# Transformer layer: gated convolution, attention and grouped mixture-of-experts feed-forward

A Trainium2 kernel in raw Bass, and a series of changes to it. Each change is traced through the code, then its result is given.

Five engines run separate instruction streams that are ordered only by semaphores. The sync queue streams weight chunks into three `wbuf` tensors, the tensor engine projects into PSUM banks 0 to 3, and the scalar engine copies each bank out and raises `proj_sb`. The vector engine then runs the gated convolution under `u_ready` and `cchain`, normalises queries and keys, and copies attention and router results out of PSUM. An expert loop of up to `NSTEP` = 40 trips, cut short at run time by `s < n`, computes 64 rows per step, and the scalar queue stores them from `ystage` into `slots_dram` under `ye_out`. After the last store gpsimd gathers two rows per token into `got`, and the vector engine adds them to `x3` with the gates.

## The inputs

The reference program's inputs, by name, type and shape:

~~~text
x_prompt: float32 [1, 256, 2048]
x_sample: float32 [8, 4, 2048]
state_conv: float32 [1, 8, 30, 1024]
cache_k: float32 [1, 8, 128, 2, 128]
cache_v: float32 [1, 8, 128, 2, 128]
norm1_g: float32 [1, 2048]
w_in: float32 [1, 2048, 3584]
conv_w: float32 [1, 31, 1024]
conv_b: float32 [1, 1024]
conv_norm_g: float32 [1, 1024]
conv_norm_b: float32 [1, 1024]
q_norm_g: float32 [1, 128]
k_norm_g: float32 [1, 128]
attn_sinks: float32 [1, 8]
w_out: float32 [1, 2048, 2048]
norm2_g: float32 [1, 2048]
w_router_group: float32 [1, 2048, 4]
b_router_group: float32 [1, 4]
w_router_expert: float32 [1, 2048, 32]
b_router_expert: float32 [1, 32]
w1: float32 [1, 32, 2048, 512]
w3: float32 [1, 32, 2048, 512]
w2: float32 [1, 32, 512, 2048]
~~~

## The kernel

This version passes the check below. Parts that the changes do not touch are left out, as marked.

~~~python
from contextlib import ExitStack
import concourse.bass as bass
import numpy as np
from concourse import mybir
F32 = mybir.dt.float32
I32 = mybir.dt.int32
U32 = mybir.dt.uint32
ALU = mybir.AluOpType
ACT = mybir.ActivationFunctionType
AX = mybir.AxisListType
P = 128
D = 2048
KT = D // P
DC = 1024
CJ = DC // P
CW = 31
PAST = CW - 1
NH, NKV, HD = 8, 2, 128
GQA = NH // NKV
W = 128
TP = 256
NB, TB = 8, 4
TS = NB * TB
T = TP + TS
TILES = [(0, P), (P, P), (TP, TS)]
NG, EG = 4, 8
NE = NG * EG
DE = 512
NA = 2 * T
BLK = 64
NSTEP = NE + NA // BLK - 1
XW = NA + BLK
GC = 512
CK = 4
NCH = KT // CK
EPS = 1e-6
SCALE = 1.0 / float(np.sqrt(HD))
MASKED = -1e30
NKS = NKV * W + NKV * TS
# ... lines 40 to 65 left out
C_ID, C_ONE, C_TRI = 0, P, 2 * P
C_ROW = 3 * P
C_COL = C_ROW + NA
C_HSEL = C_COL + 1
C_SIZE = C_HSEL + NH
CA_SIZE = NH * 2 * P + 2 * NKS
def hybrid_layer(nc, x_prompt, x_sample, state_conv, cache_k, cache_v, norm1_g, w_in, conv_w, conv_b,
# ... lines 73 to 76 left out
    with ExitStack() as ctx:
        def sem(name):
            return ctx.enter_context(nc.semaphore(name))
        def sb(name, n, dt=F32):
            return ctx.enter_context(nc.sbuf_tensor(name, [P, n], dt))
        wbuf = [sb(f"wbuf{b}", KT * GC) for b in range(3)]
        x_sb = sb("x_sb", 3 * D)
        cst = sb("cst", C_SIZE)
        small = sb("small", 32 + CJ * CW + NH)
        gains = sb("gains", 2 * KT)
        wr = sb("wr", KT * (NG + NE))
        rbias = sb("rbias", NG + NE)
        misc = sb("misc", 200)
        ktok_all = sb("ktok", 2 * NKV * HD)[:, :]
        ktok = ktok_all.rearrange("p (i c) -> p i c", i=2)
        ui = sb("ui", 64, U32)
        steps_i = sb("steps_i", 2 * 64 + 1, I32)
        R_SIZE = 2 * KT * T + (NH + NKV) * T + CJ * (PAST + TP) + CJ * NB * (PAST + TB) + 8 * T + NKV * T
        reg = sb("reg", R_SIZE)
        def view(t, at, *dims):
            n = int(np.prod(dims))
            v = t[:, at:at + n]
            if len(dims) == 1:
                return v
            names = "abc"[:len(dims)]
            return v.rearrange(f"p ({' '.join(names)}) -> p {' '.join(names)}", **dict(zip(names, dims)))
# ... lines 103 to 134 left out
        PT = view(reg, o, 2, 512)
# ... lines 136 to 167 left out
        def part(*dims):
            at[0] += int(np.prod(dims))
            assert rt0 + at[0] <= R_SIZE
            return view(reg, rt0 + at[0] - int(np.prod(dims)), *dims)
# ... lines 172 to 182 left out
        bank = [ctx.enter_context(nc.psum_tensor(f"bank{b}", [P, 512], F32)) for b in range(8)]
        slots_dram = nc.dram_tensor("expert_rows", [NSTEP * BLK, D], F32, kind="Internal").ap()
        def bk(b, *dims, at=0):
            return view(bank[b], at, *dims)
        consts_in, x_in, g_in, rows_in, state_in, kc_in, vc_in, bias_in, wr_in, x_again, outs = (
            sem(n) for n in ("consts_in", "x_in", "g_in", "rows_in", "state_in", "kc_in", "vc_in",
                             "bias_in", "wr_in", "x_again", "outs"))
        w_in_sem = [[sem(f"w_landed{b}{c}") for c in range(NCH)] for b in range(3)]
        w_free = [[sem(f"w_free{b}{c}") for c in range(NCH - 1)] for b in range(3)]
        pool_set, zero_set, rows_zero = sem("pool_set"), sem("zero_set"), sem("rows_zero")
        x_ms, x_rstd, xn_ready = sem("x_ms"), sem("x_rstd"), sem("xn_ready")
        small_ps, small_sb = sem("small_ps"), sem("small_sb")
        nT_ps, nT_sb, st_ps, st_sb = sem("nT_ps"), sem("nT_sb"), sem("st_ps"), sem("st_sb")
        kc_ps, kc_sb = sem("kc_ps"), sem("kc_sb")
        proj_ps, proj_sb, g_sb, u_ready = sem("proj_ps"), sem("proj_sb"), sem("g_sb"), sem("u_ready")
        conv_done = sem("conv_done")
        sq_done, ss_ps, rt_done, qk_ready = sem("sq_done"), sem("ss_ps"), sem("rt_done"), sem("qk_ready")
        tok_ps, tok_sb, utok_ps, utok_sb = sem("tok_ps"), sem("tok_sb"), sem("utok_ps"), sem("utok_sb")
        s_ps, s_sb, s_max, p_exp, p_ready = sem("s_ps"), sem("s_sb"), sem("s_max"), sem("p_exp"), sem("p_ready")
        pt_ps, pt_sb, o_ps, o_sb = sem("pt_ps"), sem("pt_sb"), sem("o_ps"), sem("o_sb")
        ln_ps, ln_sq, ln_rt, ln_n, mix_ready = sem("ln_ps"), sem("ln_sq"), sem("ln_rt"), sem("ln_n"), sem("mix_ready")
        y_ps, yT_sb, yt_ps, x1_part = sem("y_ps"), sem("yT_sb"), sem("yt_ps"), sem("x1_part")
        h2_ms, h2_rt, h2_rec, h2_ready = sem("h2_ms"), sem("h2_rt"), sem("h2_rec"), sem("h2_ready")
        h2T_ps, h2T_sb, lg_ps, r_sub, r_exp = sem("h2T_ps"), sem("h2T_sb"), sem("lg_ps"), sem("r_sub"), sem("r_exp")
# ... lines 207 to 216 left out
        def step_count(eng):
            return eng.value_load(steps_i[0:1, 128:129], min_val=1, max_val=NSTEP)
        @block.sync
        def _(sp):
            def group(b, src, first):
                for c in range(NCH):
                    sp.dma_start(view(wbuf[b], c * CK * GC, CK, GC), src(c, first)).then_inc(w_in_sem[b][c], 16)
            def in_cols(c, first):
                return w_in.rearrange("(p k) n -> p k n", k=KT)[:, CK * c:CK * c + CK, bass.ds(first, GC)]
            def out_cols(c, first):
                return w_out.rearrange("(k p) n -> p k n", p=P)[:, CK * c:CK * c + CK, bass.ds(first, GC)]
            for i in range(2):
                for b in range(3):
                    if i:
                        sp.wait_ge(proj_ps, 4 * b + 4)
                    group(b, in_cols, i * GC + 1024 * b)
                if i == 0:
                    sp.wait_ge(zero_set, 1)
                    zero = ktok_all.unsqueeze(1).to_broadcast([P, D // GC, GC])
                    for a in range(NSTEP * BLK // P):
                        sp.dma_start(slots_dram[P * a:P * a + P, :].rearrange("p (r c) -> p r c", c=GC), zero
                                     ).then_inc(rows_zero, 16)
            sp.wait_ge(proj_ps, 16)
            group(0, in_cols, 3072)
            for b in (1, 2):
                sp.wait_ge(proj_ps, 16 + 4 * b)
                group(b, out_cols, GC * (b - 1))
            def expert(b, e, free):
                for c in range(NCH):
                    free(c)
                    if b < 2:
                        src = (w1, w3)[b][bass.ds(e, 1)].rearrange("o (p k) n -> p (o k n)", k=KT)
                        src = src[:, CK * GC * c:CK * GC * c + CK * GC]
                    else:
                        src = w2[bass.ds(e, 1)].rearrange("o (c p) n -> p (o c) n", p=P)[:, c, :]
                    sp.dma_start(view(wbuf[b], c * CK * GC, CK * GC), src).then_inc(w_in_sem[b][c], 16)
            sp.wait_ge(proj_ps, 28)
            expert(0, 0, lambda c: None)
            for b in (1, 2):
                sp.wait_ge(y_ps, 4 * b)
                group(b, out_cols, GC * (b + 1))
            for b in (1, 2):
                sp.wait_ge(y_ps, 8 + 4 * b)
                expert(b, 0, lambda c: None)
            sp.wait_ge(steps_ready, 1)
            n = step_count(sp)
            with sp.Fori(1, NSTEP) as s:
                with sp.If(s < n):
                    e = sp.value_load(steps_i[0:1, bass.ds(s, 1)], min_val=0, max_val=NE - 1)
                    for b in range(3):
                        expert(b, e, lambda c: sp.wait_ge(w_free[b][c] if c < NCH - 1 else (h1_ps, h3_ps, ye_ps)[b], s))
        @block.gpsimd
        def _(pool):
            pool.memset(ktok_all, 0.0).then_inc(zero_set, 1)
            pool.memset(eps, EPS).then_inc(pool_set, 1)
            pool.memset(up[:, :, 0:PAST], 0.0).then_inc(pool_set, 1)
            pool.memset(ui[:, :], 0).then_inc(pool_set, 1)
            pool.wait_ge(yt_ps, 4)
            pool.wait_ge(h2T_sb, 9)
            pool.wait_ge(lg_ps, 1)
            pool.memset(xd[:, :, NA:XW], 0.0).then_inc(pool_set, 1)
            pool.wait_ge(slots_ready, 1)
            n = step_count(pool)
            pool.wait_ge(ye_out, n * 32)
            pool.sem_inc(rows_stored, 1)
            pool.wait_ge(rows_stored, 1)
            for i, (t0, nt) in enumerate(TILES):
                for c in range(2):
                    pool.indirect_dma_start(got[0:nt, 2 * i + c, :], None, slots_dram,
                                            bass.IndirectOffsetOnAxis(ap=ui[0:nt, 48 + 2 * i + c:49 + 2 * i + c], axis=0)
                                            ).then_inc(got_in[2 * i + c], 16)
        @block.scalar
        def _(act):
            act.dma_start(x3[:, 0, :], x_prompt[0:P, :]).then_inc(x_in, 16)
            act.dma_start(cst[:, :], const_small).then_inc(consts_in, 16)
            act.dma_start(x3[:, 1, :], x_prompt[P:TP, :]).then_inc(x_in, 16)
            act.dma_start(x3[0:TS, 2, :], x_sample).then_inc(x_in, 16)
            act.dma_start(g1, norm1_g.rearrange("(p k) -> p k", k=KT)).then_inc(g_in, 16)
            act.dma_start(g2, norm2_g.rearrange("(p k) -> p k", k=KT)).then_inc(g_in, 16)
            act.dma_start(rows_cw, conv_w).then_inc(rows_in, 16)
# ... lines 297 to 301 left out
            act.dma_start(state[0:4 * PAST, :, :], state_conv.rearrange("(i b) r c -> (b r) i c", i=2)
                          ).then_inc(state_in, 16)
            act.dma_start(wr3[:, :, 0:NG], w_router_group.rearrange("(p k) g -> p k g", k=KT)).then_inc(wr_in, 16)
            act.dma_start(wr3[:, :, NG:], w_router_expert.rearrange("(p k) g -> p k g", k=KT)).then_inc(wr_in, 16)
            act.dma_start(rbias[0:1, 0:NG], b_router_group.rearrange("(o g) -> o g", o=1)).then_inc(wr_in, 16)
            act.dma_start(rbias[0:1, NG:], b_router_expert.rearrange("(o g) -> o g", o=1)).then_inc(wr_in, 16)
            act.dma_start(k_sample[:, 0:W - TB, :], cache_k[:, TB:W, :]).then_inc(outs, 16)
            act.dma_start(v_sample[:, 0:W - TB, :], cache_v[:, TB:W, :]).then_inc(outs, 16)
            act.dma_start(conv_sample[:, 0:PAST - TB, :], state_conv[:, TB:PAST, :]).then_inc(outs, 16)
            for i, (t0, nt) in enumerate(TILES):
                act.wait_ge(x_in, 48)
                act.activation(xn[0:nt, i, :], x3[0:nt, i, :], ACT.Square, accum_out=misc[0:nt, 1 + i:2 + i]
                               ).then_inc(x_ms, 1)
            act.wait_ge(pool_set, 1)
            act.wait_ge(x_ms, 3)
            for i, (t0, nt) in enumerate(TILES):
# ... lines 318 to 322 left out
                act.activation(us[:, j, 0:NB * PAST].rearrange("p (r b) -> p b r", b=NB),
                               bk(j // 2, 2, NB, PAST)[:, j % 2], ACT.Copy).then_inc(st_sb, 1)
            act.wait_ge(xn_ready, 3)
            act.dma_start(kc, cache_k.rearrange("b s c -> s b c")).then_inc(kc_in, 16)
            act.dma_start(vc, cache_v.rearrange("b s c -> s b c")).then_inc(vc_in, 16)
            with act.Fori(0, 2) as i:
                act.wait_ge(u_ready, 4 * i)
                for m in range(12):
                    act.wait_ge(proj_ps, 12 * i + m + 1)
                    if m < 4:
                        act.activation(aT[:, m, :], bk(m % 4, T), ACT.Copy).then_inc(proj_sb, 1)
                    elif m < 8:
                        ins = act.activation(sgT[:, m - 4, :], bk(m % 4, T), ACT.Sigmoid)
                        ins.then_inc(proj_sb, 1)
                    else:
                        act.activation(qkT[:, bass.ds(4 * i + m - 8, 1), :].rearrange("p o t -> p (o t)"),
                                       bk(m % 4, T), ACT.Copy).then_inc(proj_sb, 1)
            for q in range(4):
                act.wait_ge(kc_ps, q + 1)
                act.activation(keysT[:, 2 * q:2 * q + 2, :].rearrange("p b k -> p (b k)"), bk(4 + q, 512), ACT.Copy
                               ).then_inc(kc_sb, 1)
            for m in range(4):
                act.wait_ge(proj_ps, 24 + m + 1)
                act.activation(qkT[:, NH + m, :] if m < 2 else vT[:, m - 2, :], bk(m, T), ACT.Copy
                               ).then_inc(proj_sb, 1)
            act.wait_ge(proj_ps, 28)
            act.dma_start(reg[:, a_bias:a_bias + CA_SIZE], const_attn).then_inc(bias_in, 16)
            for h in range(NH + NKV):
                if h == 0:
                    act.wait_ge(proj_sb, 28)
                    act.wait_ge(kc_ps, 4)
                if h >= 2:
                    act.wait_ge(ss_ps, h - 1)
                act.activation(sq[:, h % 2, :], qkT[:, h, :], ACT.Square).then_inc(sq_done, 1)
                if h >= 1:
                    g = h - 1
                    act.wait_ge(ss_ps, g + 1)
                    if g >= 2:
                        act.wait_ge(qk_ready, g - 1)
                    act.activation(rr[:, g % 2, :], bk(4 + g % 2, T), ACT.Sqrt, bias=eps, scale=1.0 / HD
                                   ).then_inc(rt_done, 1)
            g = NH + NKV - 1
            act.wait_ge(ss_ps, g + 1)
            act.wait_ge(qk_ready, g - 1)
            act.activation(rr[:, g % 2, :], bk(4 + g % 2, T), ACT.Sqrt, bias=eps, scale=1.0 / HD).then_inc(rt_done, 1)
            act.wait_ge(tok_ps, 1)
            act.activation(vtok[:, 0:2, :].rearrange("p i c -> p (i c)"), bk(6, 512), ACT.Copy).then_inc(tok_sb, 1)
            act.activation(vtok[0:TS, 2, :], bank[7][0:TS, 0:256], ACT.Copy).then_inc(tok_sb, 1)
            for u in range(10):
                act.wait_ge(s_max, u + 1)
# ... lines 373 to 400 left out
            for j in range(CJ):
                act.activation(mixT[:, j, :], mixT[:, j, :], ACT.Silu, bias=lnb[:, j:j + 1], scale=lng[:, j:j + 1]
                               ).then_inc(mix_ready, 1)
            act.wait_ge(tok_sb, 6)
            act.dma_start(k_prompt, ktok[:, 0, :]).then_inc(outs, 16)
            act.dma_start(v_prompt, vtok[:, 1, :]).then_inc(outs, 16)
            for b in range(NB):
                act.dma_start(k_sample[b, W - TB:W, :], ktok[TB * b:TB * b + TB, 1, :]).then_inc(outs, 16)
                act.dma_start(v_sample[b, W - TB:W, :], vtok[TB * b:TB * b + TB, 2, :]).then_inc(outs, 16)
            act.wait_ge(utok_sb, 4)
# ... lines 411 to 435 left out
                               scale=misc[0:nt, 13 + i:14 + i]).then_inc(h2_ready, 1)
            act.wait_ge(r_sub, 1)
            act.activation(expd, expd, ACT.Exp).then_inc(r_exp, 1)
            for k in range(KT):
                act.wait_ge(xd_ps, 2 * k + 1)
                act.activation(xd[:, k, 0:T], bk(2 * (k % 4), T), ACT.Copy, scale=g2[:, k:k + 1]).then_inc(xd_a, 1)
            act.wait_ge(rows_zero, 16 * (NSTEP * BLK // P))
            act.wait_ge(steps_ready, 1)
            n = step_count(act)
            with act.Fori(0, NSTEP) as s:
                with act.If(s < n):
                    act.wait_ge(h1_ps, s + 1)
                    act.wait_ge(hT_ready, s)
                    act.activation(h1s.rearrange("p m t -> p (m t)"), bk(0, 256), ACT.Silu).then_inc(h1_sb, 1)
                    act.wait_ge(ye_ps, s + 1)
                    act.wait_ge(ye_out, 32 * s)
                    act.activation(ystage[:, 0:512], bk(2, 512), ACT.Copy).then_inc(ye_a, 1)
                    act.wait_ge(ye_a, s + 1)
                    act.wait_ge(ye_v, s + 1)
                    for half in range(2):
                        act.dma_start(slots_dram[bass.ds(s * BLK, BLK), 1024 * half:1024 * half + 1024],
                                      ystage[BLK * half:BLK * half + BLK, :]).then_inc(ye_out, 16)
            for i, (t0, nt) in enumerate(TILES):
                act.wait_ge(y_ready, i + 1)
                dst = y_prompt[t0:t0 + nt, :] if i < 2 else y_sample
                act.dma_start(dst, x3[0:nt, i, :]).then_inc(outs, 16)
            act.wait_ge(outs, OUTS_MIX + 48)
        @block.tensor
        def _(pe):
            def turn(out, in_):
                k = in_.shape[0]
                return pe.transpose(out, in_, ident[0:k, 0:k])
# ... lines 468 to 492 left out
            def project(b, m, rhs, done):
                w = view(wbuf[b], 0, KT, GC)
                for k in range(KT):
                    ins = pe.matmul(bk(m, T), w[:, k, P * m:P * m + P], rhs[:, k, :], start=(k == 0), stop=(k == KT - 1))
                ins.then_inc(done, 1)
            pe.wait_ge(nT_sb, 9)
            pe.wait_ge(st_sb, CJ)
            pe.wait_ge(small_sb, 1)
            with pe.Fori(0, 2) as i:
                for b in range(3):
                    for c in range(NCH):
                        pe.wait_ge(w_in_sem[b][c], 16 * i + 16)
                    for m in range(4):
                        if b == 0:
                            pe.wait_ge(proj_sb, 12 * i)
                        else:
                            pe.wait_ge(proj_sb, 12 * i + 4 * b + m - 3)
                        project(b, m, nT, proj_ps)
            pe.wait_ge(kc_in, 16)
            for q in range(4):
                for b in range(2):
                    for kv in range(NKV):
                        ins = turn(bk(4 + q, P, at=256 * b + 128 * kv), kc[:, 2 * q + b, P * kv:P * kv + P])
                ins.then_inc(kc_ps, 1)
            for c in range(NCH):
                pe.wait_ge(w_in_sem[0][c], 48)
            for m in range(4):
                pe.wait_ge(proj_sb, 24 + m - 3)
                project(0, m, nT, proj_ps)
            pe.wait_ge(kc_sb, 4)
            for h in range(NH + NKV):
                pe.wait_ge(sq_done, h + 1)
                if h >= 2:
                    pe.wait_ge(rt_done, h - 1)
                pe.matmul(bk(4 + h % 2, T), ones, sq[:, h % 2, :], start=True, stop=True).then_inc(ss_ps, 1)
            for i, (t0, nt) in enumerate(TILES):
                for kv in range(NKV):
                    ins = turn(bank[6 + i // 2][0:nt, 256 * (i % 2) + P * kv:256 * (i % 2) + P * kv + P],
                               vT[:, kv, t0:t0 + nt])
            ins.then_inc(tok_ps, 1)
            pe.wait_ge(qk_ready, NH + NKV)
            pe.wait_ge(tok_sb, 2)
            for kv in range(NKV):
                turn(bank[7][:, 256 + P * kv:256 + P * kv + P], qkT[:, NH + kv, P:2 * P])
                ins = turn(bank[0][0:TS, P * kv:P * kv + P], qkT[:, NH + kv, TP:T])
            ins.then_inc(tok_ps, 1)
            pe.wait_ge(u_ready, CJ)
            for j in range(CJ):
                turn(bank[1 + j // 4][0:PAST, P * (j % 4):P * (j % 4) + P], up[:, j, TP:TP + PAST])
                if j == CJ // 2:
                    pe.wait_ge(tok_sb, 6)
                ins = turn(bank[3 - 3 * (j // 4)][0:TS, P * (j % 4):P * (j % 4) + P],
                           us[:, j, NB * PAST:])
            ins.then_inc(utok_ps, 1)
            pe.wait_ge(tok_sb, 6)
            def scores(u):
                if u >= 2:
# ... lines 550 to 565 left out
            def turn_probs(u):
                pe.wait_ge(p_ready, u + 1)
                if u:
                    pe.wait_ge(pt_sb, u if u < 9 else 10)
                if u < 8:
                    nb = u // 4 + 1
# ... lines 572 to 579 left out
            def values(u):
                pe.wait_ge(pt_sb, u + 1 if u < 8 else 2 * u - 6)
                if u >= 1:
                    pe.wait_ge(o_sb, u)
# ... lines 584 to 622 left out
            def turn_back(g):
                pe.wait_ge(yT_sb, 4 * g + 4)
                if g:
                    pe.wait_ge(x1_part, 3 * g)
                for i, (t0, nt) in enumerate(TILES):
                    for j in range(4):
                        ins = turn(bank[4 + i][0:nt, P * j:P * j + P], yT[:, j, t0:t0 + nt])
                ins.then_inc(yt_ps, 1)
# ... lines 631 to 686 left out
            pe.wait_ge(xd_v, KT)
            pe.wait_ge(pool_set, 4)
            n = step_count(pe)
            with pe.Fori(0, NSTEP) as s:
                with pe.If(s < n):
                    at = pe.value_load(steps_i[0:1, bass.ds(s + 64, 1)], min_val=0, max_val=NA)
                    for b in range(2):
                        done = (h1_ps, h3_ps)[b]
                        base = (3, 4)[b] * 16
                        w = view(wbuf[b], 0, KT, GC)
                        pe.wait_ge(hT_ready, s)
                        for c in range(NCH):
                            pe.wait_ge(w_in_sem[b][c], base + 16 * s + 16)
                            for k in range(CK * c, CK * c + CK):
                                for m in range(4):
                                    ins = pe.matmul(bk(b, BLK, at=BLK * m), w[:, k, P * m:P * m + P],
                                                    xd[:, k, bass.ds(at, BLK)], start=(k == 0 and m == 0),
                                                    stop=(k == KT - 1), skip_group_check=True)
                            if c < NCH - 1:
                                ins.then_inc(w_free[b][c], 1)
                        ins.then_inc(done, 1)
                    pe.wait_ge(hT_ready, s + 1)
                    pe.wait_ge(ye_a, s)
                    pe.wait_ge(ye_v, s)
                    w = view(wbuf[2], 0, NCH, D)
                    for c in range(NCH):
                        pe.wait_ge(w_in_sem[2][c], 64 + 16 * s + 16)
                        for q in range(4):
                            half, part = q // 2, q % 2
                            ins = pe.matmul(bank[2 + part][BLK * half:BLK * half + BLK, :], hT[:, c, :],
                                            w[:, c, 512 * q:512 * q + 512], start=(c == 0), stop=(c == NCH - 1))
                        if c < NCH - 1:
                            ins.then_inc(w_free[2][c], 1)
                    ins.then_inc(ye_ps, 1)
        @block.vector
        def _(dve):
            count = [0]
            def link(ins):
                count[0] += 1
                ins.then_inc(dchain, 1)
                dve.wait_ge(dchain, count[0])
            def mul(out, a, b):
                return dve.tensor_tensor(out, a, b, ALU.mult)
            def add(out, a, b):
                return dve.tensor_tensor(out, a, b, ALU.add)
# ... lines 732 to 745 left out
            for i, (t0, nt) in enumerate(TILES):
                per = 512 // nt
                for q in range(KT // per):
                    dve.wait_ge(nT_ps, f + 1)
                    mul(nT[:, per * q:per * q + per, t0:t0 + nt], bk(4 + f % 2, per, nt),
                        g1[:, per * q:per * q + per].unsqueeze(2).to_broadcast([P, per, nt])).then_inc(nT_sb, 1)
                    f += 1
            dve.wait_ge(pool_set, 3)
            dve.wait_ge(st_sb, CJ)
            per_tile = 2 * CW
            with dve.Fori(0, 2) as i:
                with dve.Fori(0, 4) as m:
                    j = i * 4 + m
                    dve.wait_ge(proj_sb, 12 * i + 4 + m + 1)
                    a_t = aT[:, bass.ds(m, 1), :].rearrange("p o t -> p (o t)")
                    s_t = sgT[:, bass.ds(m, 1), :].rearrange("p o t -> p (o t)")
                    u_t = up[:, bass.ds(j, 1), :].rearrange("p o t -> p (o t)")
                    us_t = us[:, bass.ds(j, 1), :].rearrange("p o (r b) -> p (o r) b", b=NB)
                    mul(u_t[:, PAST:PAST + TP], a_t[:, 0:TP], s_t[:, 0:TP])
                    mul(us_t[:, PAST:, :], a_t[:, TP:T].rearrange("p (b r) -> p r b", b=NB),
                        s_t[:, TP:T].rearrange("p (b r) -> p r b", b=NB)).then_inc(u_ready, 1)
                    dve.wait_ge(u_ready, j + 1)
                    c_t = mixT[:, bass.ds(j, 1), :].rearrange("p o t -> p (o t)")
                    cs_t = c_t[:, TP:T].rearrange("p (b r) -> p r b", b=NB)
                    tap = taps[:, bass.ds(j, 1), :].rearrange("p o w -> p (o w)")
                    cb = convb[:, bass.ds(j, 1)]
                    base = j * per_tile
                    for w in range(CW):
                        pairs = ((c_t[:, 0:TP], u_t[:, w:w + TP]), (cs_t, us_t[:, w:w + TB, :]))
                        for q, (acc, src) in enumerate(pairs):
                            if w:
                                dve.wait_ge(cchain, base + 2 * w - 1 + q)
                                ins = dve.scalar_tensor_tensor(acc, src, tap[:, w:w + 1], acc, ALU.mult, ALU.add)
                            else:
                                ins = dve.tensor_scalar(acc, src, tap[:, 0:1], cb, ALU.mult, ALU.add)
                            ins.then_inc(cchain, 1)
                    dve.wait_ge(cchain, base + per_tile)
                    dve.sem_inc(conv_done, 1)
            for h in range(NH + NKV):
                dve.wait_ge(rt_done, h + 1)
                link(dve.reciprocal(rr[:, h % 2, :], rr[:, h % 2, :]))
                dve.scalar_tensor_tensor(qkT[:, h, :], qkT[:, h, :], qg if h < NH else kg, rr[:, h % 2, :],
                                         ALU.mult, ALU.mult).then_inc(qk_ready, 1)
            dve.wait_ge(qk_ready, NH + NKV)
            for b in range(NB):
                ins = dve.tensor_copy(qs[:, b, :].rearrange("p (h t) -> p h t", h=NH),
                                      qkT[:, 0:NH, TP + TB * b:TP + TB * b + TB])
            ins.then_inc(qk_ready, 1)
            dve.wait_ge(tok_ps, 2)
            dve.wait_ge(bias_in, 16)
            dve.wait_ge(tok_sb, 2)
            dve.wait_ge(rows_zero, 16 * (NSTEP * BLK // P))
            dve.tensor_copy(ktok[:, 0, :], bank[7][:, 256:512]).then_inc(tok_sb, 2)
            dve.tensor_copy(ktok[0:TS, 1, :], bank[0][0:TS, 0:256]).then_inc(tok_sb, 2)
            dve.wait_ge(utok_ps, 1)
            for g in range(2):
                dve.tensor_copy(utok[0:PAST, 0, 512 * g:512 * g + 512], bank[1 + g][0:PAST, :]).then_inc(utok_sb, 1)
                dve.tensor_copy(utok[0:TS, 1, 512 * g:512 * g + 512], bank[3 - 3 * g][0:TS, :]).then_inc(utok_sb, 1)
# ... lines 804 to 823 left out
            def normalise(u):
# ... lines 825 to 829 left out
                if u < 8:
                    kw = P * (u // 4 + 1)
                    v = prob[:, u % 2, 0:2 * kw].rearrange("p (h k) -> p h k", h=2)
                    mul(v, v, den.unsqueeze(2).to_broadcast([P, 2, kw])).then_inc(p_ready, 1)
                else:
                    v = probs[:, u % 2, :]
                    dve.tensor_scalar(v, v, den, None, ALU.mult).then_inc(p_ready, 1)
            def heads_out(u):
                dve.wait_ge(o_ps, u + 1)
                if u < 8:
                    h = CJ + 2 * (u % 4)
                    dve.tensor_copy(mixT[:, h:h + 2, P * (u // 4):P * (u // 4) + P], bk(7, 2, P)).then_inc(o_sb, 1)
                else:
                    t0 = TP + 4 * TB * (u - 8)
                    for b in range(4):
                        ins = dve.tensor_copy(mixT[:, CJ:KT, t0 + TB * b:t0 + TB * b + TB], bk(7, NH, TB, at=32 * b))
                    ins.then_inc(o_sb, 1)
# ... lines 847 to 859 left out
            link(dve.reciprocal(lrstd, lrstd))
            mul(mixT[:, 0:CJ, :], mixT[:, 0:CJ, :], lrstd.unsqueeze(1).to_broadcast([P, CJ, T])).then_inc(ln_n, 1)
            dve.wait_ge(x_again, 48)
            for g in range(4):
# ... lines 864 to 872 left out
            for i, (t0, nt) in enumerate(TILES):
                per = 512 // nt
                for q in range(KT // per):
                    dve.wait_ge(h2T_ps, f + 1)
                    mul(h2T[:, per * q:per * q + per, t0:t0 + nt], bk(4 + f % 2, per, nt),
                        g2[:, per * q:per * q + per].unsqueeze(2).to_broadcast([P, per, nt])).then_inc(h2T_sb, 1)
                    f += 1
            def over(i):
                return slice(0, TILES[i][1])
            link(dve.memset(reg[:, rt0:R_SIZE], 0.0))
            link(dve.memset(lg8[:, :, NG:], -3e38))
            dve.wait_ge(lg_ps, 1)
            for i in range(3):
                dve.tensor_copy(lg8[over(i), i, 0:NG], bank[6][over(i), 64 * i:64 * i + NG])
                link(dve.tensor_copy(le[over(i), i, :], bank[6][over(i), 64 * i + NG:64 * i + NG + NE]))
            for i in range(3):
                link(dve.max(mg[over(i), i, :], lg8[over(i), i, :]))
                link(dve.max_index(ui[over(i), 8 * i:8 * i + 8], mg[over(i), i, :], lg8[over(i), i, :]))
            link(dve.tensor_copy(gf, ui[:, 0:24].rearrange("p (i e) -> p i e", i=3)[:, :, 0]))
            link(dve.tensor_tensor(gone, row[:, 0:NG].unsqueeze(1).to_broadcast([P, 3, NG]),
                                   gf.unsqueeze(2).to_broadcast([P, 3, NG]), ALU.is_equal))
            for i in range(3):
                link(mul(prod[:, i, :].rearrange("p (g e) -> p g e", g=NG), le[:, i, :].rearrange("p (g e) -> p g e", g=NG),
# ... lines 896 to 900 left out
            link(dve.tensor_tensor(dg[:, :, 0:NG], lg8[:, :, 0:NG], mg[:, :, 0:1].to_broadcast([P, 3, NG]), ALU.subtract))
            dve.tensor_tensor(dg[:, :, NG:NG + 1], me[:, :, 1:2], me[:, :, 0:1], ALU.subtract).then_inc(r_sub, 1)
            for e, c in ((e1, 0), (e2, 1)):
                link(dve.tensor_copy(e, ui[:, 24:48].rearrange("p (i e) -> p i e", i=3)[:, :, c]))
# ... lines 905 to 950 left out
            link(dve.tensor_copy(steps_i[0:1, 0:NSTEP], bank[6][0:1, 256:256 + NSTEP]))
            dve.tensor_copy(steps_i[0:1, 64:64 + NSTEP], bank[6][0:1, 320:320 + NSTEP]).then_inc(steps_ready, 1)
            dve.wait_ge(steps_ready, 1)
            dve.tensor_copy(ui[:, 48:54], slot.rearrange("p i c -> p (i c)")).then_inc(slots_ready, 1)
# ... lines 955 to 958 left out
            with dve.Fori(0, NSTEP) as s:
                with dve.If(s < n):
                    dve.wait_ge(h1_sb, s + 1)
                    dve.wait_ge(h3_ps, s + 1)
                    mul(hT.rearrange("p m t -> p (m t)"), h1s.rearrange("p m t -> p (m t)"), bk(1, 256)).then_inc(hT_ready, 1)
                    dve.wait_ge(ye_ps, s + 1)
                    dve.wait_ge(ye_out, 32 * s)
                    dve.tensor_copy(ystage[:, 512:1024], bk(3, 512)).then_inc(ye_v, 1)
            for i in range(3):
                v = over(i)
                for c, gt in enumerate((gate1, gate2)):
                    dve.wait_ge(got_in[2 * i + c], 16)
                    ins = dve.scalar_tensor_tensor(x3[v, i, :], got[v, 2 * i + c, :], gt[v, i:i + 1], x3[v, i, :],
                                                   ALU.mult, ALU.add)
                    if c:
                        ins.then_inc(y_ready, 1)
                    else:
                        link(ins)
OUTS_MIX = 16 * (3 + 2 + 2 * NB + 1 + TB)
_INS = ["x_prompt", "x_sample", "state_conv", "cache_k", "cache_v", "norm1_g", "w_in", "conv_w", "conv_b",
        "conv_norm_g", "conv_norm_b", "q_norm_g", "k_norm_g", "attn_sinks", "w_out", "norm2_g",
        "w_router_group", "b_router_group", "w_router_expert", "b_router_expert", "w1", "w3", "w2"]
_SHAPES = {"x_prompt": (TP, D), "x_sample": (TS, D), "state_conv": (NB, PAST, DC), "cache_k": (NB, W, NKV * HD),
           "cache_v": (NB, W, NKV * HD)}
_OUTS = [((TP, D), (1, TP, D)), ((TS, D), (NB, TB, D)), ((PAST, DC), (1, 1, PAST, DC)),
# ... lines 984 to 986 left out
def kernel(**inputs):
# ... lines 988 to 991 left out
    for name in _INS:
# ... lines 993 to 995 left out
        args.append(nc.dram_tensor(f"in_{name}", a.shape, F32, kind="ExternalInput").ap())
    for name, a in zip(("const_small", "const_attn"), shape_constants()):
        arrays[name] = a
        args.append(nc.dram_tensor(name, a.shape, F32, kind="ExternalInput").ap())
    for i, (shape, _) in enumerate(_OUTS):
        args.append(nc.dram_tensor(f"out_{i}", shape, F32, kind="ExternalOutput").ap())
# ... lines 1002 to 1005 left out
~~~

## The check

Each version is built for the chip and then run in the instruction-level simulator with its race detector on. The run must end, and the outputs must be finite and agree with the reference within bounds. A version can fail by a data race (a PSUM bank conflict among them), a semaphore race, a deadlock, NaN or inf, wrong values, a read of memory that it has not written, or a refusal by the build. The simulator fills memory that was never written with NaN and refuses most reads of bytes that still belong to an earlier tile.

## Change 1, to the kernel above

~~~diff
--- before.py
+++ after.py
@@ -230,12 +230,6 @@
                     if i:
                         sp.wait_ge(proj_ps, 4 * b + 4)
                     group(b, in_cols, i * GC + 1024 * b)
-                if i == 0:
-                    sp.wait_ge(zero_set, 1)
-                    zero = ktok_all.unsqueeze(1).to_broadcast([P, D // GC, GC])
-                    for a in range(NSTEP * BLK // P):
-                        sp.dma_start(slots_dram[P * a:P * a + P, :].rearrange("p (r c) -> p r c", c=GC), zero
-                                     ).then_inc(rows_zero, 16)
             sp.wait_ge(proj_ps, 16)
             group(0, in_cols, 3072)
             for b in (1, 2):
@@ -439,7 +433,6 @@
             for k in range(KT):
                 act.wait_ge(xd_ps, 2 * k + 1)
                 act.activation(xd[:, k, 0:T], bk(2 * (k % 4), T), ACT.Copy, scale=g2[:, k:k + 1]).then_inc(xd_a, 1)
-            act.wait_ge(rows_zero, 16 * (NSTEP * BLK // P))
             act.wait_ge(steps_ready, 1)
             n = step_count(act)
             with act.Fori(0, NSTEP) as s:
@@ -794,7 +787,6 @@
             dve.wait_ge(tok_ps, 2)
             dve.wait_ge(bias_in, 16)
             dve.wait_ge(tok_sb, 2)
-            dve.wait_ge(rows_zero, 16 * (NSTEP * BLK // P))
             dve.tensor_copy(ktok[:, 0, :], bank[7][:, 256:512]).then_inc(tok_sb, 2)
             dve.tensor_copy(ktok[0:TS, 1, :], bank[0][0:TS, 0:256]).then_inc(tok_sb, 2)
             dve.wait_ge(utok_ps, 1)
~~~

The change removes the DMAs that zero `slots_dram` and both waits on `rows_zero`, while the `ktok_all` memset on gpsimd stays. Two things are to be checked: whether the memset of `ktok_all` is ordered before the vector engine's copies into `ktok` by some remaining wait, and whether every `slots_dram` row that the indirect gathers read has been stored by an executed step.

gpsimd issues `pool.memset(ktok_all, 0.0)` first, then the memsets of `eps`, `up` and `ui`, which each add 1 to `pool_set`. The vector engine passes `dve.wait_ge(pool_set, 3)` before its convolution loop, and its copies into `ktok` come after that loop. The Trainium skill's page "GPSIMD Engine Reference" states that a core starts an instruction only after its share of the one before, and that an instruction completes when all eight cores are done. A completed `ui` memset therefore implies a completed `ktok_all` memset.

Executed step s stores two halves of 1024 columns, so rows 64s to 64s + 63 are filled across all 2048 columns. `pool.wait_ge(ye_out, n * 32)` covers both stores of all n steps. Only indices in `ui[0:nt, ...]`, those of real tokens, are gathered. In the printed kernel an unstored row would hold zeros, and `x3` would lose that expert's term. That kernel matches the reference and the index arithmetic is unchanged, so every gathered row is a stored one.

Verdict: it passes the check.

Result: the version passed the check.

## Change 2, to the kernel above

~~~diff
--- before.py
+++ after.py
@@ -439,7 +439,6 @@
             for k in range(KT):
                 act.wait_ge(xd_ps, 2 * k + 1)
                 act.activation(xd[:, k, 0:T], bk(2 * (k % 4), T), ACT.Copy, scale=g2[:, k:k + 1]).then_inc(xd_a, 1)
-            act.wait_ge(rows_zero, 16 * (NSTEP * BLK // P))
             act.wait_ge(steps_ready, 1)
             n = step_count(act)
             with act.Fori(0, NSTEP) as s:
@@ -531,7 +530,6 @@
                                vT[:, kv, t0:t0 + nt])
             ins.then_inc(tok_ps, 1)
             pe.wait_ge(qk_ready, NH + NKV)
-            pe.wait_ge(tok_sb, 2)
             for kv in range(NKV):
                 turn(bank[7][:, 256 + P * kv:256 + P * kv + P], qkT[:, NH + kv, P:2 * P])
                 ins = turn(bank[0][0:TS, P * kv:P * kv + P], qkT[:, NH + kv, TP:T])
~~~

The change removes the scalar engine's wait on `rows_zero` before the expert loop and the tensor engine's wait for `tok_sb` to reach 2 before the `qkT` transposes. Two things are to be checked: whether the zero writes to `slots_dram` are ordered before the `ystage` stores, and whether the transposes into `bank[7]` are ordered after the scalar engine's copy from `bank[7]` to `vtok`.

The zero fill is `NSTEP * BLK // P` = 20 DMAs, which bring `rows_zero` to 320. The vector engine still waits for that count before its two copies into `ktok`, and each copy adds 2 to `tok_sb`. The scalar engine's two `vtok` copies add the other 2. Its `act.wait_ge(tok_sb, 6)`, which stands ahead of the expert loop, therefore passes only after all the zeros have landed, and the `ystage` stores stay ordered behind them.

The scalar engine copies `bank[7][0:TS, 0:256]` into `vtok` after its last `ACT.Sqrt` that raises `rt_done`. Between raising `tok_ps` and its `qkT` transposes into `bank[7]` the tensor engine now has only `pe.wait_ge(qk_ready, NH + NKV)`, a count of 10. The tenth `qk_ready` needs the tenth `rt_done`, which that last Sqrt raises, before both `vtok` copies. Nothing tells the tensor engine that they have finished.

The transpose writes columns 256 onward on partitions 0-127, and the copy reads columns 0 to 255 on partitions 0-31. The Trainium skill's page "PSUM — Partial Sum Buffer" forbids two engines at once in one bank and quadrant, even at disjoint columns.

Verdict: it fails with a data race.

Result: the version failed with a data race.

~~~text
PsumBankConflict: PSUM bank conflict (core 0): PE WRITE(bank7) and the earlier Activation READ(bank7) both use PSUM bank 7, partitions 0-31, and nothing orders them: the earlier instruction is Activation instruction #92 and engine PE is only synchronized with Activation instructions through #90. Two engines may not access one 2048-byte PSUM bank within the same 32-partition quadrant at the same time, reads included and whether or not their bytes overlap (here partitions 0-31 on Activation and 0-127 on PE): the bank is one single-ported RAM per partition and the hardware does not arbitrate. On trn2 the NEFF runs to completion and NRT reports TRAINIUM_NC_ERROR_TYPE_PSUM_COLLISION (NRT_EXEC_COMPLETED_WITH_ERR, code 1004), a colliding read can return corrupted data and a colliding Activation or DVE write is mostly dropped; measured for every pairing of a PE write, an Activation read or write and a DVE read or write in one block, clean across quadrants and across banks. Order the two with a semaphore wait, or put them on different banks. (neuron-cc's scheduler fences such pairs, in a pass concourse does not run; Tile serializes the accesses to each PSUM bank.)
[cut]
~~~

## Change 3, on top of change 1

~~~diff
--- before.py
+++ after.py
@@ -87,8 +87,7 @@
         wr = sb("wr", KT * (NG + NE))
         rbias = sb("rbias", NG + NE)
         misc = sb("misc", 200)
-        ktok_all = sb("ktok", 2 * NKV * HD)[:, :]
-        ktok = ktok_all.rearrange("p (i c) -> p i c", i=2)
+        ktok = sb("ktok", 2 * NKV * HD)[:, :].rearrange("p (i c) -> p i c", i=2)
         ui = sb("ui", 64, U32)
         steps_i = sb("steps_i", 2 * 64 + 1, I32)
         R_SIZE = 2 * KT * T + (NH + NKV) * T + CJ * (PAST + TP) + CJ * NB * (PAST + TB) + 8 * T + NKV * T
@@ -189,7 +188,7 @@
                              "bias_in", "wr_in", "x_again", "outs"))
         w_in_sem = [[sem(f"w_landed{b}{c}") for c in range(NCH)] for b in range(3)]
         w_free = [[sem(f"w_free{b}{c}") for c in range(NCH - 1)] for b in range(3)]
-        pool_set, zero_set, rows_zero = sem("pool_set"), sem("zero_set"), sem("rows_zero")
+        pool_set = sem("pool_set")
         x_ms, x_rstd, xn_ready = sem("x_ms"), sem("x_rstd"), sem("xn_ready")
         small_ps, small_sb = sem("small_ps"), sem("small_sb")
         nT_ps, nT_sb, st_ps, st_sb = sem("nT_ps"), sem("nT_sb"), sem("st_ps"), sem("st_sb")
@@ -261,7 +260,6 @@
                         expert(b, e, lambda c: sp.wait_ge(w_free[b][c] if c < NCH - 1 else (h1_ps, h3_ps, ye_ps)[b], s))
         @block.gpsimd
         def _(pool):
-            pool.memset(ktok_all, 0.0).then_inc(zero_set, 1)
             pool.memset(eps, EPS).then_inc(pool_set, 1)
             pool.memset(up[:, :, 0:PAST], 0.0).then_inc(pool_set, 1)
             pool.memset(ui[:, :], 0).then_inc(pool_set, 1)
@@ -272,8 +270,6 @@
             pool.wait_ge(slots_ready, 1)
             n = step_count(pool)
             pool.wait_ge(ye_out, n * 32)
-            pool.sem_inc(rows_stored, 1)
-            pool.wait_ge(rows_stored, 1)
             for i, (t0, nt) in enumerate(TILES):
                 for c in range(2):
                     pool.indirect_dma_start(got[0:nt, 2 * i + c, :], None, slots_dram,
~~~

The change removes the `ktok_all` memset, the semaphores `zero_set` and `rows_zero`, and gpsimd's increment of and wait on `rows_stored` before the gathers. Two things are to be checked: whether gpsimd's wait on `ye_out` by itself orders the `slots_dram` stores before the indirect gathers, and whether every element of `ktok` that is read has been written by the vector engine's copies.

Each executed step issues two stores from `ystage`, and each adds 16 to `ye_out`, so n steps bring it to exactly 32n. `pool.wait_ge(ye_out, n * 32)` therefore passes only when every store has given its full count. The Trainium skill's page "DMA: Bandwidth & Descriptors" states that the full increment means the data has landed, and that the issuing engine should wait on it before a dependent DMA. gpsimd does this itself and issues the gathers itself. The removed `rows_stored` pair was raised and awaited by gpsimd alone, so it ordered no other engine.

`ktok` holds two parts of 256 columns. `dve.tensor_copy(ktok[:, 0, :], bank[7][:, 256:512])` fills all 128 rows of part 0, and the second copy fills rows 0 to 31 of part 1. `k_prompt` reads part 0. The eight `k_sample` stores read `ktok[TB * b:TB * b + TB, 1, :]`, which is rows 0 to 31. All of them follow `act.wait_ge(tok_sb, 6)`, a count that includes both copies. Rows 32 to 127 of part 1 have no printed reader.

Verdict: it passes the check.

Result: the version passed the check.

## Change 4, to the kernel above

~~~diff
--- before.py
+++ after.py
@@ -225,6 +225,7 @@
                 return w_in.rearrange("(p k) n -> p k n", k=KT)[:, CK * c:CK * c + CK, bass.ds(first, GC)]
             def out_cols(c, first):
                 return w_out.rearrange("(k p) n -> p k n", p=P)[:, CK * c:CK * c + CK, bass.ds(first, GC)]
+            sp.wait_ge(x_in, 48)
             for i in range(2):
                 for b in range(3):
                     if i:
@@ -277,7 +278,7 @@
             pool.memset(xd[:, :, NA:XW], 0.0).then_inc(pool_set, 1)
             pool.wait_ge(slots_ready, 1)
             n = step_count(pool)
-            pool.wait_ge(ye_out, n * 32)
+            pool.wait_ge(ye_out, 32 * n + 32)
             pool.sem_inc(rows_stored, 1)
             pool.wait_ge(rows_stored, 1)
             for i, (t0, nt) in enumerate(TILES):
@@ -287,6 +288,9 @@
                                             ).then_inc(got_in[2 * i + c], 16)
         @block.scalar
         def _(act):
+            act.sem_inc(proj_sb, 4)
+            act.sem_inc(ye_a, 1)
+            act.sem_inc(ye_out, 32)
             act.dma_start(x3[:, 0, :], x_prompt[0:P, :]).then_inc(x_in, 16)
             act.dma_start(cst[:, :], const_small).then_inc(consts_in, 16)
             act.dma_start(x3[:, 1, :], x_prompt[P:TP, :]).then_inc(x_in, 16)
@@ -326,7 +330,7 @@
             act.dma_start(kc, cache_k.rearrange("b s c -> s b c")).then_inc(kc_in, 16)
             act.dma_start(vc, cache_v.rearrange("b s c -> s b c")).then_inc(vc_in, 16)
             with act.Fori(0, 2) as i:
-                act.wait_ge(u_ready, 4 * i)
+                act.wait_ge(u_ready, 4 * i + 4)
                 for m in range(12):
                     act.wait_ge(proj_ps, 12 * i + m + 1)
                     if m < 4:
@@ -349,7 +353,7 @@
             act.dma_start(reg[:, a_bias:a_bias + CA_SIZE], const_attn).then_inc(bias_in, 16)
             for h in range(NH + NKV):
                 if h == 0:
-                    act.wait_ge(proj_sb, 28)
+                    act.wait_ge(proj_sb, 32)
                     act.wait_ge(kc_ps, 4)
                 if h >= 2:
                     act.wait_ge(ss_ps, h - 1)
@@ -445,13 +449,13 @@
             with act.Fori(0, NSTEP) as s:
                 with act.If(s < n):
                     act.wait_ge(h1_ps, s + 1)
-                    act.wait_ge(hT_ready, s)
+                    act.wait_ge(hT_ready, s + 1)
                     act.activation(h1s.rearrange("p m t -> p (m t)"), bk(0, 256), ACT.Silu).then_inc(h1_sb, 1)
                     act.wait_ge(ye_ps, s + 1)
-                    act.wait_ge(ye_out, 32 * s)
+                    act.wait_ge(ye_out, 32 * s + 32)
                     act.activation(ystage[:, 0:512], bk(2, 512), ACT.Copy).then_inc(ye_a, 1)
-                    act.wait_ge(ye_a, s + 1)
-                    act.wait_ge(ye_v, s + 1)
+                    act.wait_ge(ye_a, s + 2)
+                    act.wait_ge(ye_v, s + 2)
                     for half in range(2):
                         act.dma_start(slots_dram[bass.ds(s * BLK, BLK), 1024 * half:1024 * half + 1024],
                                       ystage[BLK * half:BLK * half + BLK, :]).then_inc(ye_out, 16)
@@ -503,10 +507,7 @@
                     for c in range(NCH):
                         pe.wait_ge(w_in_sem[b][c], 16 * i + 16)
                     for m in range(4):
-                        if b == 0:
-                            pe.wait_ge(proj_sb, 12 * i)
-                        else:
-                            pe.wait_ge(proj_sb, 12 * i + 4 * b + m - 3)
+                        pe.wait_ge(proj_sb, 12 * i + 4 * b + m + 1)
                         project(b, m, nT, proj_ps)
             pe.wait_ge(kc_in, 16)
             for q in range(4):
@@ -517,7 +518,7 @@
             for c in range(NCH):
                 pe.wait_ge(w_in_sem[0][c], 48)
             for m in range(4):
-                pe.wait_ge(proj_sb, 24 + m - 3)
+                pe.wait_ge(proj_sb, 24 + m + 1)
                 project(0, m, nT, proj_ps)
             pe.wait_ge(kc_sb, 4)
             for h in range(NH + NKV):
@@ -705,9 +706,9 @@
                             if c < NCH - 1:
                                 ins.then_inc(w_free[b][c], 1)
                         ins.then_inc(done, 1)
-                    pe.wait_ge(hT_ready, s + 1)
-                    pe.wait_ge(ye_a, s)
-                    pe.wait_ge(ye_v, s)
+                    pe.wait_ge(hT_ready, s + 2)
+                    pe.wait_ge(ye_a, s + 1)
+                    pe.wait_ge(ye_v, s + 1)
                     w = view(wbuf[2], 0, NCH, D)
                     for c in range(NCH):
                         pe.wait_ge(w_in_sem[2][c], 64 + 16 * s + 16)
@@ -720,6 +721,9 @@
                     ins.then_inc(ye_ps, 1)
         @block.vector
         def _(dve):
+            dve.sem_inc(u_ready, 4)
+            dve.sem_inc(hT_ready, 1)
+            dve.sem_inc(ye_v, 1)
             count = [0]
             def link(ins):
                 count[0] += 1
@@ -756,7 +760,7 @@
             with dve.Fori(0, 2) as i:
                 with dve.Fori(0, 4) as m:
                     j = i * 4 + m
-                    dve.wait_ge(proj_sb, 12 * i + 4 + m + 1)
+                    dve.wait_ge(proj_sb, 12 * i + 8 + m + 1)
                     a_t = aT[:, bass.ds(m, 1), :].rearrange("p o t -> p (o t)")
                     s_t = sgT[:, bass.ds(m, 1), :].rearrange("p o t -> p (o t)")
                     u_t = up[:, bass.ds(j, 1), :].rearrange("p o t -> p (o t)")
@@ -764,7 +768,7 @@
                     mul(u_t[:, PAST:PAST + TP], a_t[:, 0:TP], s_t[:, 0:TP])
                     mul(us_t[:, PAST:, :], a_t[:, TP:T].rearrange("p (b r) -> p r b", b=NB),
                         s_t[:, TP:T].rearrange("p (b r) -> p r b", b=NB)).then_inc(u_ready, 1)
-                    dve.wait_ge(u_ready, j + 1)
+                    dve.wait_ge(u_ready, j + 5)
                     c_t = mixT[:, bass.ds(j, 1), :].rearrange("p o t -> p (o t)")
                     cs_t = c_t[:, TP:T].rearrange("p (b r) -> p r b", b=NB)
                     tap = taps[:, bass.ds(j, 1), :].rearrange("p o w -> p (o w)")
@@ -962,7 +966,7 @@
                     dve.wait_ge(h3_ps, s + 1)
                     mul(hT.rearrange("p m t -> p (m t)"), h1s.rearrange("p m t -> p (m t)"), bk(1, 256)).then_inc(hT_ready, 1)
                     dve.wait_ge(ye_ps, s + 1)
-                    dve.wait_ge(ye_out, 32 * s)
+                    dve.wait_ge(ye_out, 32 * s + 32)
                     dve.tensor_copy(ystage[:, 512:1024], bk(3, 512)).then_inc(ye_v, 1)
             for i in range(3):
                 v = over(i)
~~~

The change starts `proj_sb`, `ye_a`, `ye_out`, `u_ready`, `hT_ready` and `ye_v` at offsets, raises many waits to match, and makes sync wait on `x_in`. Two things are to be checked: whether the rewritten `proj_sb` waits keep `project` from overwriting a bank before its copy, and whether accesses behind the unedited `pe.wait_ge(u_ready, CJ)` and `pe.wait_ge(hT_ready, s)` remain ordered.

`act.sem_inc(proj_sb, 4)` heads the scalar stream, so `proj_sb` is 4 plus the copies made. Projection q = 12i + 4b + m writes bank m, last used by projection q - 4, whose copy is number q - 3. The wait `12 * i + 4 * b + m + 1` equals (q - 3) + 4, so that copy is done. For q below 4 the offset alone meets it, and `24 + m + 1` continues the same rule.

`pe.wait_ge(u_ready, CJ)` now covers only 8 - 4 = 4 products. The tensor engine has already passed `pe.wait_ge(qk_ready, NH + NKV)`, however. The vector engine raises `qk_ready` after the convolution loop, where `dve.wait_ge(u_ready, j + 5)` demanded 12 at j = 7, so all eight products exist.

`pe.wait_ge(hT_ready, s)` now covers s - 1 products. In step s - 1 the tensor engine passed `pe.wait_ge(hT_ready, s + 2)`, which there is s + 1, so s products were done. The last of them read bank 1 and waited on `h1_sb`, which follows the read of bank 0. The `x_in` loads need nothing from sync.

Verdict: it passes the check.

Result: the version passed the check.

## Change 5, on top of change 4

~~~diff
--- before.py
+++ after.py
@@ -225,7 +225,6 @@
                 return w_in.rearrange("(p k) n -> p k n", k=KT)[:, CK * c:CK * c + CK, bass.ds(first, GC)]
             def out_cols(c, first):
                 return w_out.rearrange("(k p) n -> p k n", p=P)[:, CK * c:CK * c + CK, bass.ds(first, GC)]
-            sp.wait_ge(x_in, 48)
             for i in range(2):
                 for b in range(3):
                     if i:
@@ -537,7 +536,7 @@
                 turn(bank[7][:, 256 + P * kv:256 + P * kv + P], qkT[:, NH + kv, P:2 * P])
                 ins = turn(bank[0][0:TS, P * kv:P * kv + P], qkT[:, NH + kv, TP:T])
             ins.then_inc(tok_ps, 1)
-            pe.wait_ge(u_ready, CJ)
+            pe.wait_ge(u_ready, 4 + CJ)
             for j in range(CJ):
                 turn(bank[1 + j // 4][0:PAST, P * (j % 4):P * (j % 4) + P], up[:, j, TP:TP + PAST])
                 if j == CJ // 2:
@@ -695,7 +694,7 @@
                         done = (h1_ps, h3_ps)[b]
                         base = (3, 4)[b] * 16
                         w = view(wbuf[b], 0, KT, GC)
-                        pe.wait_ge(hT_ready, s)
+                        pe.wait_ge(hT_ready, s + 1)
                         for c in range(NCH):
                             pe.wait_ge(w_in_sem[b][c], base + 16 * s + 16)
                             for k in range(CK * c, CK * c + CK):
~~~

The change removes sync's wait on `x_in` before the first weight loads and raises the tensor engine's waits on `u_ready` to `4 + CJ` and `hT_ready` to `s + 1`. Two things are to be checked: whether both raised counts are reached without depending on work behind those waits, and whether the first `group` loads into `wbuf` need no ordering after the `x_in` loads.

`u_ready` gets 4 from `dve.sem_inc(u_ready, 4)` and 1 from each of eight convolution channels, 12 in all, which is `4 + CJ`. The largest count those channels wait for is `12 * i + 8 + m + 1` = 24 on `proj_sb`, that is 20 copies after the offset of 4. Those copies come from projections that the tensor engine issued before this wait, so nothing behind it is needed.

`hT_ready` starts at 1 and gains 1 per step. `pe.wait_ge(hT_ready, s + 1)` needs the products of steps 0 to s - 1. In step s - 1 the tensor engine already passed `pe.wait_ge(hT_ready, s + 2)`, which there is the same count. At s = 0 the initial 1 meets it.

The first `group` loads read `w_in` and write `wbuf`, three tensors made by `sb(f"wbuf{b}", KT * GC)`. The `x_in` loads read `x_prompt` and `x_sample` and write `x3`. The tensor engine waits for the weights on `w_in_sem[b][c]`, and the scalar engine waits for the inputs on `act.wait_ge(x_in, 48)`. The two sets touch different tensors and raise different semaphores, so neither set needs the other.

Verdict: it passes the check.

Result: the version passed the check.
